# A change to a kernel

A Trainium2 kernel in raw Bass. Each change is traced through the code before it is run; then its result is given, and at the end why.

## The inputs

From the reference program:

~~~python
D_MODEL = 1024
BATCH = 1
SEQ = 512
DEPTH = 1
CHUNK = 64
EPS = 1e-6
ROPE_THETA = 10000.0
N_BRANCH = 3
D_BRANCH = 1024
MLSTM_HEADS = 4
MLSTM_HD = 256
D_MLSTM = MLSTM_HEADS * MLSTM_HD
CONV_W = 4
MLSTM_F_BIAS = 3.0
DSA_HEADS = 8
DSA_HD = 128
D_DSA = DSA_HEADS * DSA_HD
IDX_HEADS = 8
IDX_HD = 64
DSA_TOPK = 256
Q_BLOCK = 128
N_MEM = 256
MEM_HEADS = 4
MEM_HD = 256
D_MEM = MEM_HEADS * MEM_HD
SPLITS = (2 * D_MLSTM, D_MLSTM, 2 * MLSTM_HEADS, D_MLSTM, D_MLSTM,
          D_DSA, D_DSA, D_DSA, D_DSA, IDX_HEADS * IDX_HD, IDX_HD, IDX_HEADS,
          D_MEM, D_MEM, N_BRANCH * D_MODEL)
D_IN = (2 * D_MLSTM + D_MLSTM + 2 * MLSTM_HEADS + D_MLSTM + D_MLSTM
        + 4 * D_DSA + IDX_HEADS * IDX_HD + IDX_HD + IDX_HEADS
        + 2 * D_MEM + N_BRANCH * D_MODEL)
kernel_name = 'hybrid_mlstm_dsa_memxattn_block'
_drawn_inputs = setup_inputs
def setup_inputs(seed: int = 0) -> dict:
    key = jax.random.key(seed)
    ks = jax.random.split(key, 18)
    f32 = jnp.float32
    nrm = lambda k, shape, scale: jax.random.normal(k, shape, f32) * scale
    gain = lambda k, shape: 1.0 + 0.02 * jax.random.normal(k, shape, f32)
    x = jax.random.normal(ks[0], (BATCH, SEQ, D_MODEL), f32)
    mem = jax.random.normal(ks[1], (BATCH, N_MEM, D_MODEL), f32)
    offsets = jax.random.randint(ks[2], (BATCH, 1), 0, 1024, dtype=jnp.int32)
    positions = offsets + jnp.arange(SEQ, dtype=jnp.int32)[None, :]
    gate_off = jnp.array([0.0, MLSTM_F_BIAS], f32)[None, :, None]
    return {
        'x': x,
        'mem': mem,
        'positions': positions,
        'norm_g': gain(ks[3], (DEPTH, D_MODEL)),
        'mem_norm_g': gain(ks[4], (DEPTH, D_MODEL)),
        'w_in': nrm(ks[5], (DEPTH, D_MODEL, D_IN), D_MODEL ** -0.5),
        'conv_w': nrm(ks[6], (DEPTH, CONV_W, 2 * D_MLSTM), CONV_W ** -0.5),
        'conv_b': nrm(ks[7], (DEPTH, 2 * D_MLSTM), 0.01),
        'mlstm_gate_b': gate_off + nrm(ks[8], (DEPTH, 2, MLSTM_HEADS), 0.1),
        'mlstm_norm_g': gain(ks[9], (DEPTH, MLSTM_HEADS, MLSTM_HD)),
        'dsa_q_norm_g': gain(ks[10], (DEPTH, DSA_HD)),
        'dsa_k_norm_g': gain(ks[11], (DEPTH, DSA_HD)),
        'mem_q_norm_g': gain(ks[12], (DEPTH, MEM_HD)),
        'mem_k_norm_g': gain(ks[13], (DEPTH, MEM_HD)),
        'w_mem_kv': nrm(ks[14], (DEPTH, D_MODEL, 2 * D_MEM), D_MODEL ** -0.5),
        'w_branch': nrm(ks[15], (DEPTH, N_BRANCH, D_BRANCH, D_MODEL), D_BRANCH ** -0.5),
        'w_out': nrm(ks[16], (DEPTH, D_MODEL, D_MODEL), D_MODEL ** -0.5),
    }
def setup_inputs(seed=0):
    import zlib
    import numpy as np
    out = dict(_drawn_inputs(seed))
    spreads = {}
    factors = {'norm_g': 6.448,
     'mem_norm_g': 8.0,
     'conv_b': 8.0,
     'mlstm_norm_g': 8.0,
     'dsa_q_norm_g': 8.0,
     'dsa_k_norm_g': 8.0,
     'mem_q_norm_g': 8.0,
     'mem_k_norm_g': 8.0}
    for name, (base, spread) in spreads.items():
        noise = np.random.default_rng([zlib.crc32(name.encode()), seed]).standard_normal(out[name].shape)
        drawn = base * np.exp(spread * noise) if base else spread * noise
        out[name] = __import__('jax').numpy.asarray(drawn.astype(out[name].dtype))
    for name, factor in factors.items():
        out[name] = (out[name] * factor).astype(out[name].dtype)
    return out
~~~

## The kernel

This version passes the check below. Parts that the changes do not touch are left out, as marked.

~~~python
from contextlib import ExitStack
import numpy as np
import concourse.bass as bass
from concourse import mybir
F32 = mybir.dt.float32
F32R = mybir.dt.float32r
I32 = mybir.dt.int32
ALU = mybir.AluOpType
ACT = mybir.ActivationFunctionType
AX = mybir.AxisListType.X
P = 128
S = 512
D = 1024
TT = S // P
KT = D // P
KH = KT // 2
MEM = 256
MT = MEM // P
# ... lines 19 to 24 stand in the diff
M_HEADS, M_HD = 4, 256
TOPK = 128
EPS = 1e-6
# ... lines 28 to 66 left out
KV_PANEL, IDX_PANEL = (0, 1, 2, 4), 3
# ... lines 68 to 71 left out
MS = _plan.take(M_HEADS, 2 * M_HEADS, (M_HEADS,) * 4)
BS = _plan.take(2 * B_HEADS, 6 * B_HEADS, (2 * B_HEADS, 2 * B_HEADS, 2 * B_HEADS, B_HEADS))
AS = _plan.take(3 * A_HEADS, 5 * A_HEADS, (3 * A_HEADS,) * 4)
GB = _plan.take(4, 8, (4,) * 4)
GA = _plan.take(4, 8, (4,) * 4)
# ... lines 77 to 79 left out
        self.eng, self.sem, self.n, self.turn, self.base, self.per = eng, sem, 0, None, 0, 0
# ... lines 81 to 89 left out
        self.turn, self.per, self.base, self.entered = turn, per, self.n - first * per, self.n
# ... lines 91 to 94 left out
        self.turn = None
def hybrid_block(nc, x, mem, positions, norm_g, mem_norm_g, w_in, conv_w, conv_b, mlstm_gate_b,
# ... lines 97 to 99 left out
    with ctx:
        def sb(name, shape, dt=F32):
            return ctx.enter_context(nc.sbuf_tensor(name, shape, dt))
        def sem(name):
            return ctx.enter_context(nc.semaphore(name))
        hT_hi = sb("hT_hi", [P, KT, S], F32R)
        hT_lo = sb("hT_lo", [P, KT, S], F32R)
        w_raw = sb("w_raw", [P, 2, KH, S])
        w_hi = sb("w_hi", [P, 2, KH, S], F32R)
        w_lo = sb("w_lo", [P, 2, KH, S], F32R)
        y_hi = sb("y_hi", [P, KT, S], F32R)
        y_lo = sb("y_lo", [P, KT, S], F32R)
        yF = sb("yF", [P, KT * S])
        merged = sb("merged", [P, KT * S])
        ident = sb("ident", [P, P])
# ... lines 115 to 118 left out
        cols = sb("cols", [P, 92])
# ... lines 120 to 124 left out
        arena = sb("arena", [P, 9216])
        maxrow = sig[0:A_HEADS, 1, :]
        small = sb("small", [P, 192])
# ... lines 128 to 135 stand in the diff
        vec_rows = arena[0:92, 5 * D:5 * D + P]
        gain_rows = arena[:, 7 * D + P:7 * D + 3 * P]
        y_flat = [y[:, :, :].rearrange("p k n -> p (k n)") for y in (y_hi, y_lo)]
        memT_hi, memT_lo = [y[:, 0:KT * MEM].rearrange("p (k n) -> p k n", k=KT) for y in y_flat]
        idx2_hi, idx2_lo = [y[:, KT * MEM:KT * (MEM + I_COLS)].rearrange("p (k n) -> p k n", k=KT) for y in y_flat]
# ... lines 141 to 157 left out
        km_junk = arena[:, 5632:5888]
        kiF = arena[0:I_COLS, 8 * D + 512:9 * D]
        km_raw = merged[:, 2048:4096]
        rows = merged[0:A_HEADS, 0:2048].rearrange("p (r n) -> p r n", r=4)
        kmT = arena[:, 0:2048].rearrange("p (h n) -> p h n", h=M_HEADS)
        vm = arena[:, 2048:4096].rearrange("p (m n) -> p m n", m=MT)
# ... lines 164 to 187 left out
        xss, xrs = small[:, 8:14], small[:, 14:20]
        kss, krs = small[:, 20:28], small[:, 28:36]
# ... lines 190 to 201 left out
        a_den, a_ri, a_ss, a_s = (small2[:, 30 + 4 * j:34 + 4 * j] for j in range(4))
        scratch = small2[0:1, 48:52]
# ... lines 204 to 213 stand in the diff
        w_first_hi, w_first_lo = sem("w_first_hi"), sem("w_first_lo")
        idx2_hi_done, idx2_lo_done = sem("idx2_hi_done"), sem("idx2_lo_done")
        proj_done = [sem(f"proj_done{b}") for b in range(4)]
        bank_empty = [sem(f"bank_empty{b}") for b in range(4)]
        dve_step, act_step, pool_step = sem("dve_step"), sem("act_step"), sem("pool_step")
        consts = sem("consts")
        x_ssq, x_var, x_rstd, x_scaled = sem("x_ssq"), sem("x_var"), sem("x_rstd"), sem("x_scaled")
        x_turned, xT_hi, xT_lo = sem("x_turned"), sem("xT_hi"), sem("xT_lo")
# ... lines 222 to 231 left out
        km_squared, km_var, km_rstd, km_normed = (sem("km_squared"), sem("km_var"),
                                                             sem("km_rstd"), sem("km_normed"))
# ... lines 234 to 237 left out
        m_scaled, m_pturned, m_pcopied, m_vcopied, m_out, m_y = (sem("m_scaled"), sem("m_pturned"), sem("m_pcopied"),
# ... lines 239 to 250 left out
                                                sem("a_ozd"))
        g_merged, ones_set = sem("g_merged"), sem("ones_set")
# ... lines 253 to 258 stand in the diff
        wb = [w_branch[0, j] for j in range(3)]
        def turns_of(eng, steps, n, per, body):
# ... lines 261 to 269 left out
        def _(sp):
            def load(p, parts):
                for kh in range(2):
                    sp.wait_ge(w_lo_done, p * 2 + (kh - 1))
                    at = 0
                    for w, c0, n in parts:
                        sp.dma_start(w_raw[:, kh, :, at:at + n], w_cols(w, kh * KH, c0, n)).then_inc(w_landed[kh], 16)
                        at += n
            def load_half(p, w, c0, kh):
                sp.wait_ge(w_lo_done, p * 2 + kh - 1)
                sp.dma_start(w_raw[:, kh], w_cols(w, kh * KH, c0, 512)).then_inc(w_landed[kh], 16)
# ... lines 281 to 294 stand in the diff
                sp.dma_start(idx2_raw, w_idx2).then_inc(idx2_landed, 16)
                sp.dma_start(vec_rows[0:64, :], conv_w[0].rearrange("j (b n) -> (j b) n", n=P)).then_inc(vec_landed, 16)
                sp.dma_start(vec_rows[64:80, :], conv_b[0].rearrange("(b n) -> b n", n=P)).then_inc(vec_landed, 16)
                sp.dma_start(vec_rows[80:88, :], mlstm_norm_g[0].rearrange("h (b n) -> (h b) n", n=P)).then_inc(vec_landed, 16)
                sp.dma_start(vec_rows[88:90, :], mem_q_norm_g[0].rearrange("(b n) -> b n", n=P)).then_inc(vec_landed, 16)
                sp.dma_start(vec_rows[90:92, :], mem_k_norm_g[0].rearrange("(b n) -> b n", n=P)).then_inc(vec_landed, 16)
# ... lines 301 to 307 stand in the diff
                load(h + MS[0], [(wi, h * M_HD + C_QM, M_HD), (wi, h * M_HD + C_ZM, M_HD)])
            with sp.Fori(0, B_HEADS) as h:
                load(h * 2 + BS[0], [(wi, h * P + (C_QB + c * D), P) for c in range(3)])
                load(h * 2 + (BS[0] + 1), [(wi, h * P + C_ZB, P), (wi, h * P + (C_GATE + 2 * D), P), (wb[2], h * P, P)])
# ... lines 312 to 320 left out
            for t in range(TT):
                sp.dma_start(x_in[:, t], x[0, t * P:(t + 1) * P, :]).then_inc(x_again, 16)
            with sp.Fori(0, 2) as c:
                load(c + OUT[0], [(wo, c * 512, 512)])
            for c in range(2):
                for t in range(TT):
                    sp.wait_ge(bank_empty[t], OUT[2][t] + c + 1)
                    sp.dma_start(out[0, t * P:(t + 1) * P, c * 512:(c + 1) * 512],
                                 x_in[:, t, c * 512:(c + 1) * 512]).then_inc(out_sent, 16)
            sp.wait_ge(out_sent, 16 * 2 * TT)
        @block.tensor
        def _(pe):
# ... lines 333 to 343 stand in the diff
                return ins
            def panel(p, blocks, hooks=None):
                hooks = hooks or {}
                slot = 0
                for kh in range(2):
                    pe.wait_ge(w_lo_done, p * 2 + (kh + 1))
                    for n, (b, used, lhs, rhs, width, before) in enumerate(blocks):
# ... lines 351 to 361 left out
                        elif n == len(blocks) - 1:
                            ins.then_inc(w_used, 1)
# ... lines 364 to 367 left out
            def tokens(pair, t):
                return lambda kh: [lambda k, k0, w=w: w[:, k0 + k, t * P:(t + 1) * P] for w in pair]
            def all_tokens(pair):
                return lambda kh: [lambda k, k0, w=w: w[:, k0 + k, :] for w in pair]
            hT, yT = (hT_hi, hT_lo), (y_hi, y_lo)
# ... lines 373 to 387 stand in the diff
                pe.wait_ge(xT_lo, 9)
                turn(att[2][:, 0:92], vec_rows, ident[0:92, 0:92]).then_inc(vec_turned, 1)
            def ki_transposes():
                pe.wait_ge(bank_empty[NARROW_BANK], 2)
                pe.wait_ge(xT_lo, 10)
# ... lines 393 to 424 left out
            def logit(u):
# ... lines 426 to 434 left out
                mm(att[u % 3][:, 0:n], q, idxT[6][:, 0:n], start=True, stop=False)
                mm(att[u % 3][:, 0:n], q, idxT[7][:, 0:n], start=False, stop=True).then_inc(logits, 1)
# ... lines 437 to 446 stand in the diff
                        for hook in hooks.get(slot, ()):
                            hook()
                        b = 2 * (i % 2) + m
# ... lines 450 to 480 stand in the diff
                pe.wait_ge(xT_lo, 11 + kh)
                ins = products(banks[NARROW_BANK][0:I_COLS, :],
                               [lambda k, k0, w=w: w[:, k0 + k, :] for w in (idx2_hi, idx2_lo)],
                               all_tokens(hT)(kh), kh * KH, kh == 0, kh == 1)
# ... lines 485 to 632 left out
            def a_numerators(h):
                pe.wait_ge(a_atd, h * 4 + 4)
                if isinstance(h, int) and h == 0:
                    pe.wait_ge(ones_set, 1)
                pe.wait_ge(bank_empty[3], h * 3 + (AS[2][3] + 3))
                for t in range(TT):
                    for s in range(t + 1):
                        c = st_off(s) + (t - s) * P
                        ins = mm(att[t][:, 0:A_HD + 1], a_at[:, c:c + P], a_v[:, s, :], start=(s == 0), stop=(s == t))
                    ins.then_inc(a_num, 1)
            def a_turn_h(h):
                pe.wait_ge(a_hnd, h * 4 + 4)
                for e in range(2):
                    for t in range(TT):
                        ins = turn(att[e][:, t * P:(t + 1) * P], a_hn[:, t, e * P:(e + 1) * P], ident[:, :])
                    ins.then_inc(a_turned, 1)
# ... lines 649 to 662 left out
                                            for t in range(TT)])
            def a_spread_max_of(h):
# ... lines 665 to 680 stand in the diff
        @block.scalar
        def _(act):
            A_ = nc.scalar.activation
            steps = Steps(act, act_step)
            def split_hi(p, kh, loads, n, before=None):
                act.wait_ge(w_landed[kh], loads * 16)
                if kh == 1 and before is not None:
                    act.wait_ge(proj_done[before[0]], before[1])
                elif kh == 0 and not (isinstance(p, int) and p == 0):
                    act.wait_ge(w_used, p)
                A_(w_hi[:, kh, :, 0:n], w_raw[:, kh, :, 0:n], ACT.Copy).then_inc(w_hi_done, 1)
            def split_y(src, tiles=range(KT)):
# ... lines 693 to 774 stand in the diff
                    .then_inc(q_high, 1)
            def idx_copy(f):
                n = (2, 3, 4, 5, 6, 7, 0, 1)[f]
                act.wait_ge(idx_turned, n + 1)
                A_(idxT[f], att[(3, 0, 3, 3, 3, 3, 1, 2)[f]][:, :], ACT.Copy).then_inc(idx_copied, 1)
            act.wait_ge(proj_done[NARROW_BANK], 2)
            A_(kiF, banks[NARROW_BANK][0:I_COLS, :], ACT.Copy).then_inc(bank_empty[NARROW_BANK], 1)
# ... lines 782 to 791 left out
            def relus(lo, hi):
                for u in range(lo, hi):
# ... lines 794 to 797 left out
                    A_(relu[:, u % 2, 0:(t + 1) * P], att[u % 3][:, 0:(t + 1) * P], ACT.Relu,
                       scale=I_HD ** -0.5).then_inc(relued, 1)
# ... lines 800 to 833 left out
            def m_evac(h, first):
                for e in range(2):
                    act.wait_ge(proj_done[e], h + (MS[2][e] + 1))
                    if first and e == 0:
                        act.wait_ge(vec_copied, 2)
                        act.wait_ge(km_var, 1)
                    A_(m_qT[:, e, :], banks[e][:, :], ACT.Copy, scale=gqk[:, e:e + 1])
                    ins = A_(m_sq[:, e, :], banks[e][:, :], ACT.Square)
                    ins.then_inc(bank_empty[e], 1)
                for e in range(2):
                    b = 2 + e
                    act.wait_ge(proj_done[b], h + (MS[2][b] + 1))
                    if not first and e == 0:
                        act.wait_ge(m_y, h * 2)
                    A_(m_zs[:, e, :], banks[b][:, :], ACT.Silu).then_inc(bank_empty[b], 1)
            def m_body(h, first, last):
                p = h + MS[0]
                split_hi(p, 1, h * 2 + (MS[1] + 2), 512, (3, h + MS[2][3]))
                if first:
                    for g in range(M_HEADS):
                        act.wait_ge(km_turned, g + 1)
                        A_(kmT[:, g, :], att[g][:, :], ACT.Copy).then_inc(km_ready, 1)
# ... lines 856 to 869 stand in the diff
                    if t == 0:
                        act.wait_ge(b_bias, h + 1)
                    s_t = score[:, off(t):off(t + 1)]
                    A_(s_t, s_t, ACT.Exp, bias=nb[:, t:t + 1], scale=m_ps[:, t:t + 1],
                       accum_out=rsum[:, t:t + 1]).then_inc(b_exp, 1)
            def b_raw_copies(h, first):
                for t in range(TT):
                    act.wait_ge(proj_done[t], h * (2, 2, 2, 1)[t] + (BS[2][t] + 1))
                    if t == 0:
                        if first:
                            act.wait_ge(m_out, 2 * M_HEADS)
# ... lines 881 to 886 stand in the diff
                if first:
                    m_exps(M_HEADS - 1)
                else:
                    b_exps(h - 1)
                split_hi(p + 1, 0, h * 6 + (BS[1] + 6), 384)
# ... lines 892 to 900 stand in the diff
                    split_hi(p + 2, 0, h * 6 + (BS[1] + 9), 384)
                act.wait_ge(proj_done[0], h * 2 + (BS[2][0] + 2))
                if not first:
                    act.wait_ge(b_y, h)
                A_(b_zs, banks[0][:, :], ACT.Silu).then_inc(bank_empty[0], 1)
                act.wait_ge(proj_done[1], h * 2 + (BS[2][1] + 2))
                if not first:
                    act.wait_ge(bank_empty[2], h * 2 + BS[2][2])
                A_(sig[:, 0], banks[1][:, :], ACT.Sigmoid).then_inc(bank_empty[1], 1)
# ... lines 910 to 912 left out
            def a_norm(h):
                act.wait_ge(a_rinv, h + 1)
                for t in range(TT):
                    ins = A_(a_hn[:, t, :], att[t][:, 0:A_HD], ACT.Square, scale=a_ri[:, t:t + 1],
                             accum_out=a_ss[:, t:t + 1])
# ... lines 918 to 999 left out
        def _(dve):
# ... lines 1001 to 1003 left out
            def split_lo(p, kh, n):
                dve.wait_ge(w_hi_done, p * 2 + (kh + 1))
                V.tensor_tensor(w_lo[:, kh, :, 0:n], w_raw[:, kh, :, 0:n], w_hi[:, kh, :, 0:n].bitcast(F32),
                                ALU.subtract).then_inc(w_lo_done, 1)
            def split_y(src, times, tiles=range(KT)):
                for k in tiles:
                    dve.wait_ge(ys_hi, (times - 1) * KT + k + 1)
                    V.tensor_tensor(y_lo[:, k, :], src[:, k * S:(k + 1) * S], y_hi[:, k, :].bitcast(F32),
# ... lines 1012 to 1088 stand in the diff
            dve.wait_ge(vec_copied, 1)
            V.tensor_tensor(gqk[:, :], cols[:, 88:90], cols[:, 90:92], ALU.mult).then_inc(vec_copied, 1)
# ... lines 1091 to 1097 left out
            for part in (TWO_PI_HI, TWO_PI_MID, TWO_PI_LO):
                then(V.scalar_tensor_tensor(ang, turns, -part, ang, ALU.mult, ALU.add))
            then(V.tensor_scalar(turns, ang, float(np.pi / 2), float(-2 * np.pi), ALU.is_gt, ALU.mult))
            then(V.scalar_tensor_tensor(turns, ang, float(np.pi / 2), turns, ALU.add, ALU.add))
# ... lines 1102 to 1111 stand in the diff
                    V.tensor_copy(src32[:, :, half * 32:(half + 1) * 32],
                                  src.rearrange("p t (i two) -> p t i two", two=2)[:, :, :, 0]).then_inc(tabs32, 1)
            def rotate(a, b, src, cos, sin, heads):
                cb = cos.unsqueeze(1).to_broadcast([P, heads, I_HD])
# ... lines 1116 to 1167 left out
            def sums(lo, hi):
                for u in range(lo, hi):
# ... lines 1170 to 1175 left out
                    else:
                        V.scalar_tensor_tensor(acc, r, wi8[:, t, h:h + 1], acc, ALU.mult, ALU.add).then_inc(summed, 1)
# ... lines 1178 to 1180 left out
            rotate_keys()
            gate_in()
# ... lines 1183 to 1190 stand in the diff
            split_lo(KV_PANEL[3], 1, 512)
            q_lows(2)
            sums(4, 14)
            split_lo(MS[0], 0, 512)
# ... lines 1195 to 1198 left out
            def top_round(t):
                row = score[:, off(t):off(t + 1)]
                held()
                then(V.max(top8, row))
                held()
                then(V.match_replace(row, top8, row, TAKEN))
# ... lines 1205 to 1227 left out
            def m_rest(h):
                dve.wait_ge(bank_empty[3], h + (MS[2][3] + 1))
                for e in range(2):
                    dve.wait_ge(m_out, h * 2 + (e + 1))
                    V.tensor_tensor(yF[:, bass.ds(h * (2 * S) + e * S, S)], att[1 + e][:, :], m_zs[:, e, :],
                                    ALU.mult).then_inc(m_y, 1)
            def m_body(h, first, last):
                p = h + MS[0]
                split_lo(p, 1, 512)
                if first:
                    gate_scans()
                else:
# ... lines 1240 to 1246 stand in the diff
                    m_scale_p(h - 1)
                    m_probs(h - 1)
                split_lo(p + 1, 0, 384 if last else 512)
# ... lines 1250 to 1304 left out
            def b_body(h, first, last):
# ... lines 1306 to 1312 left out
                if first:
                    m_scale_p(M_HEADS - 1)
# ... lines 1315 to 1341 stand in the diff
                for b in range(4):
                    dve.wait_ge(proj_done[b], h * 3 + (AS[2][b] + 1))
# ... lines 1344 to 1454 left out
        def _(pool):
# ... lines 1456 to 1508 left out
def kernel(**inputs):
# ... lines 1510 to 1515 left out
    half = B_HD // 2
# ... lines 1517 to 1527 left out
~~~

## The check

Each version is built for the chip and then run in the instruction-level simulator with its race detector on. The run must end, and the outputs must be finite and agree with the reference within bounds. A version can fail by a data race, a semaphore race, a deadlock, NaN or inf, wrong values, a read of memory that it has not written, or a refusal by the build. The simulator fills memory that was never written with NaN and refuses most reads of bytes that still belong to an earlier tile. The race detector takes semaphore waits and drains, with what follows from them, as order. Queue order serves between TensorE's matmuls and transposes, except in the row-tile case below; on another engine it does not order a compute instruction's write after an earlier compute instruction's read, whatever the distance. It also counts as data races, when nothing orders them, two engines on one PSUM bank and 32-partition quadrant, reads included; two matmuls from different row tiles of one tiling mode into one bank and quadrant; and two Pool instructions in which different Q7 cores both read or both write the same 16 partitions, the cores being counted from each operand's start partition. A wait on an engine's compute instruction covers its earlier compute instructions. Most reads of SBUF or PSUM bytes last written under another tensor's name are refused, padding included.

## Change 1, to the kernel above

~~~diff
--- before.py
+++ after.py
@@ -19,6 +19,9 @@
 CONV = 4
 X_TILES = (1, 2, 3, 0)
 TURN_BANK = (0, 1, 0, 1, 2, 3, 0, 1, 2, 3, 0, 1)
+PIECES = ((0, 0, 1), (0, 1, 2), (0, 2, 3), (0, 3, 4), (1, 0, 2), (1, 2, 4), (0, 0, 2), (0, 2, 4))
+LAST_PIECES = {3: 16, 5: 16, 7: 32}
+WARM_TURNS = (8, 5)
 A_HEADS, A_HD = 4, 256
 B_HEADS, B_HD = 8, 128
 I_HEADS, I_HD = 8, 64
@@ -128,8 +131,8 @@
         x_in = yF[:, :].rearrange("p (t n) -> p t n", t=TT)
         mem_in = merged[:, 0:MT * D].rearrange("p (t n) -> p t n", t=MT)
         g_row = arena[:, 0:D]
-        memg_row = arena[0:1, D:2 * D]
-        ones_row = arena[0:1, 5 * D + 2 * P:5 * D + 3 * P]
+        memg_rows = arena[0:KT, D:D + P]
+        memg_col = cols[:, 0:KT]
         x_sc = arena[:, 2 * D:4 * D].rearrange("p (b n) -> p b n", b=2)
         junk = arena[:, 4 * D:5 * D]
         idx2_raw = arena[:, 8 * D - KT * I_COLS:8 * D].rearrange("p (k n) -> p k n", k=KT)
@@ -204,10 +207,11 @@
         banks = [ctx.enter_context(nc.psum_tensor(f"proj{b}", [P, S], F32)) for b in range(4)]
         att = [ctx.enter_context(nc.psum_tensor(f"att{b}", [P, S], F32)) for b in range(4)]
         x_landed = [sem(f"x_landed{t}") for t in range(TT)]
-        mem_landed = [sem(f"mem_landed{m}") for m in range(MT)]
-        g_landed, memg_landed, memg_spread = sem("g_landed"), sem("memg_landed"), sem("memg_spread")
-        first_landed = [sem(f"first_landed{k}") for k in range(KH - 1)]
-        ident_set, ones_row_set = sem("ident_set"), sem("ones_row_set")
+        mem_landed = [sem(f"mem_landed{n}") for n in range(2 * MT)]
+        g_landed, memg_landed, memg_turned = sem("g_landed"), sem("memg_landed"), sem("memg_turned")
+        memg_copied, mem_hi = sem("memg_copied"), sem("mem_hi")
+        piece_landed = [None if j in LAST_PIECES else sem(f"piece_landed{j}") for j in range(len(PIECES))]
+        ident_set = sem("ident_set")
         small_landed, vec_landed, ang_landed = sem("small_landed"), sem("vec_landed"), sem("ang_landed")
         w_landed, idx2_landed = [sem("w_landed0"), sem("w_landed1")], sem("idx2_landed")
         w_hi_done, w_lo_done, w_used = sem("w_hi_done"), sem("w_lo_done"), sem("w_used")
@@ -253,6 +257,10 @@
         ys_hi, ys_lo = sem("ys_hi"), sem("ys_lo")
         x_again, out_sent = sem("x_again"), sem("out_sent")
         block = ctx.enter_context(nc.Block())
+        def pieces_to(j):
+            return sum(1 for i in range(j + 1) if i not in LAST_PIECES)
+        def half_tile(n):
+            return (n % 2, n // 2) if n < 2 * MT else (n // 2, n % 2)
         def w_cols(w, k0, c0, n):
             return w[k0 * P:(k0 + KH) * P, bass.ds(c0, n)].rearrange("(k p) n -> p k n", p=P)
         wi, wkv, wo = w_in[0], w_mem_kv[0], w_out[0]
@@ -281,14 +289,33 @@
             def load_x(tiles):
                 for t in tiles:
                     sp.dma_start(x_in[:, t], x[0, t * P:(t + 1) * P, :]).then_inc(x_landed[t], 16)
-            for m in range(MT):
-                sp.dma_start(mem_in[:, m], mem[0, m * P:(m + 1) * P, :]).then_inc(mem_landed[m], 16)
-            sp.dma_start(w_raw[:, 1], w_cols(wkv, KH, 0, 512)).then_inc(w_landed[1], 16)
+            def load_mem(n):
+                m, half = half_tile(n)
+                at = slice(half * 512, (half + 1) * 512)
+                sp.dma_start(mem_in[:, m, at], mem[0, m * P:(m + 1) * P, at]).then_inc(mem_landed[n], 16)
+            def load_piece(j, c0):
+                kh, k0, k1 = PIECES[j]
+                sp.dma_start(w_raw[:, kh, k0:k1, :], wkv[(kh * KH + k0) * P:(kh * KH + k1) * P, c0:c0 + 512]
+                             .rearrange("(k p) n -> p k n", p=P))\
+                    .then_inc(w_landed[kh] if j in LAST_PIECES else piece_landed[j], 16)
+            load_mem(0)
+            for j in range(4):
+                load_piece(j, 0)
+            load_mem(1)
+            load_mem(2)
+            load_piece(4, 0)
+            load_piece(5, 0)
+            load_mem(3)
+            sp.wait_ge(w_lo_done, 1)
+            load_piece(6, 512)
+            load_piece(7, 512)
             sp.dma_start(g_row, norm_g.partition_broadcast(P)).then_inc(g_landed, 16)
-            load_x(X_TILES[:2])
-            load_half(KV_PANEL[1], wkv, 512, 0)
-            load_x(X_TILES[2:])
+            load_x(X_TILES[:1])
             load_half(KV_PANEL[1], wkv, 512, 1)
+            load_half(KV_PANEL[2], wkv, 2 * 512, 0)
+            load_x(X_TILES[1:3])
+            load_half(KV_PANEL[2], wkv, 2 * 512, 1)
+            load_x(X_TILES[3:])
             with nc.allow_non_contiguous_dma(reason="a few columns of vectors"):
                 sp.dma_start(pos_i, pos_cols).then_inc(ang_landed, 16)
                 sp.dma_start(invf, inv_freq.partition_broadcast(P)).then_inc(ang_landed, 16)
@@ -301,7 +328,6 @@
                 sp.dma_start(gain_rows[:, 0:P], dsa_q_norm_g.partition_broadcast(P)).then_inc(small_landed, 16)
                 sp.dma_start(gain_rows[:, P:2 * P], dsa_k_norm_g.partition_broadcast(P)).then_inc(small_landed, 16)
                 sp.dma_start(gate_b, mlstm_gate_b[0].rearrange("k h -> h k")).then_inc(small_landed, 16)
-            load(KV_PANEL[2], [(wkv, 2 * 512, 512)])
             load(IDX_PANEL, [(wi, C_QI, 512)])
             load(KV_PANEL[3], [(wkv, 3 * 512, 512)])
             with sp.Fori(0, M_HEADS) as h:
@@ -333,11 +359,11 @@
             mm, turn = nc.tensor.matmul, nc.tensor.transpose
             def products(ps, lhs, rhs, k0, first, last, before_k=None, mid=()):
                 for k in range(KH):
-                    if before_k is not None:
-                        pe.wait_ge(*before_k[k])
                     if k == KH // 2:
                         for hook in mid:
                             hook()
+                    if before_k is not None and before_k[k] is not None:
+                        pe.wait_ge(*before_k[k])
                     for j, (a, b) in enumerate(((0, 0), (0, 1), (1, 0))):
                         ins = mm(ps, lhs[a](k, k0), rhs[b](k, k0), start=(first and k == 0 and j == 0),
                                  stop=(last and k == KH - 1 and j == 2))
@@ -373,15 +399,19 @@
             def y_split(times):
                 return [(ys_lo, (times - 1) * KT + (kh + 1) * KH) for kh in range(2)]
             def turn_tile(n):
-                tile, half = n // 2, n % 2
-                pe.wait_ge(x_scaled, n + 1 if n < 2 * MT else MT + tile + 1)
+                tile, half = half_tile(n)
+                if n < 2 * MT:
+                    pe.wait_ge(mem_landed[n], 16)
+                else:
+                    pe.wait_ge(x_scaled, tile - MT + 1)
                 if n in (2, 3):
                     pe.wait_ge(xT_lo, n - 1)
                 if n >= 6:
                     pe.wait_ge(xT_lo, n - 3)
                 for k in range(4):
                     ins = turn(att[TURN_BANK[n]][:, k * P:(k + 1) * P],
-                               x_sc[:, tile % 2, (half * 4 + k) * P:(half * 4 + k + 1) * P], ident[:, :])
+                               (mem_in[:, tile] if n < 2 * MT else x_sc[:, tile % 2])
+                               [:, (half * 4 + k) * P:(half * 4 + k + 1) * P], ident[:, :])
                 ins.then_inc(x_turned, 1)
             def vector_transposes():
                 pe.wait_ge(vec_landed, 16 * 5)
@@ -437,10 +467,10 @@
             def some(call, lo, hi):
                 return [lambda u=u: call(u) for u in range(lo, hi)]
             memT = (memT_hi, memT_lo)
-            def kv_panel(i, hooks, first_k=None):
+            def kv_panel(i, hooks, by_piece=(None, None)):
                 p = KV_PANEL[i]
                 for kh in range(2):
-                    if first_k is None or kh == 1:
+                    if by_piece[kh] is None:
                         pe.wait_ge(w_lo_done, 2 * p + kh + 1)
                     for m in range(MT):
                         slot = 2 * kh + m
@@ -450,31 +480,28 @@
                         if kh == 0:
                             pe.wait_ge(bank_empty[b], KV_BANK_USES[i])
                         if i == 0:
-                            pe.wait_ge(xT_lo, 2 * m + kh + 1)
+                            pe.wait_ge(xT_lo, slot + 1)
                         ins = products(banks[b][:, :], tokens(memT, m)(kh), w_as_rhs(512)(kh), kh * KH, kh == 0, kh == 1,
-                                       first_k if slot == 0 else None, hooks.get(slot + 0.5, ()))
+                                       by_piece[kh] if m == 0 else None, hooks.get(slot + 0.5, ()))
                         if kh == 1:
                             ins.then_inc(proj_done[b], 1)
                         elif m == MT - 1:
                             ins.then_inc(w_used, 1)
-            def busy():
-                mm(att[0][:, :].rearrange("p (k n) -> p k n", k=4), ident[:, :],
-                   ident[:, :].unsqueeze(1).to_broadcast([P, 4, P]), start=True, stop=True)
+            def warm(n):
+                for _ in range(n):
+                    turn(att[3][:, 0:P], ident[:, :], ident[:, :])
             pe.wait_ge(ident_set, 1)
-            busy()
-            pe.wait_ge(ones_row_set, 1)
+            warm(WARM_TURNS[0])
             pe.wait_ge(memg_landed, 16)
-            for half in range(2):
-                mm(att[2 + half][:, :], ones_row, memg_row[:, half * 512:(half + 1) * 512], start=True, stop=True)\
-                    .then_inc(memg_spread, 1)
-            busy()
-            busy()
+            turn(att[2][:, 0:KT], memg_rows, ident[0:KT, 0:KT]).then_inc(memg_turned, 1)
             turn_tile(0)
-            turn_tile(1)
-            kv_panel(0, {1: some(turn_tile, 2, 4), 3: some(turn_tile, 4, 6)},
-                     [(w_first_lo, 1), (w_first_lo, 2), (w_first_lo, 3), (w_lo_done, 1)])
-            kv_panel(1, {1: some(turn_tile, 6, 8), 3: some(turn_tile, 8, 10)})
-            kv_panel(2, {1: some(turn_tile, 10, 12), 2: [vector_transposes]})
+            warm(WARM_TURNS[1])
+            kv_panel(0, {0.5: some(turn_tile, 1, 2), 1: some(turn_tile, 2, 3), 2: some(turn_tile, 3, 4)},
+                     ([(w_first_lo, 1), (w_first_lo, 2), (w_first_lo, 3), (w_lo_done, 1)],
+                      [(w_first_lo, 4), None, (w_lo_done, 2), None]))
+            kv_panel(1, {2: some(turn_tile, 4, 6)}, ([(w_first_lo, 5), None, (w_lo_done, 3), None], None))
+            kv_panel(2, {1: some(turn_tile, 6, 8), 2: some(turn_tile, 8, 10), 3: some(turn_tile, 10, 12),
+                         3.5: [vector_transposes]})
             pe.wait_ge(idx2_lo_done, 1)
             pe.wait_ge(bank_empty[NARROW_BANK], 1)
             for kh in range(2):
@@ -665,16 +692,16 @@
                 pe.wait_ge(a_params, h + 1)
                 a_spread_max(h)
             turns_of(pe, None, A_HEADS, 0, a_body)
-            def gated(sec, j, n, before, hooks=None):
+            def gated(sec, j, order, before, hooks=None):
                 panel(j + sec[0], [(b, j + sec[2][b], w_as_lhs(b * P), all_tokens(hT if b < 2 else yT), S,
-                                    before if b == 2 else None) for b in (2, 3, 0, 1)], hooks)
+                                    before if b == 2 else None) for b in order], hooks)
             g = A_HEADS - 1
-            gated(GB, 0, 0, y_split(2), {1: [lambda: a_numerators(g)], 5: [lambda: a_turn_h(g)]})
+            gated(GB, 0, (2, 3, 0, 1), y_split(2), {1: [lambda: a_numerators(g)], 5: [lambda: a_turn_h(g)]})
             with pe.Fori(1, 4) as j:
-                gated(GB, j, 0, None)
-            gated(GA, 0, 0, y_split(3))
+                gated(GB, j, (2, 3, 0, 1), None)
+            gated(GA, 0, (0, 1, 2, 3), y_split(3))
             with pe.Fori(1, 4) as j:
-                gated(GA, j, 0, None)
+                gated(GA, j, (2, 3, 0, 1), None)
             for c in range(2):
                 panel(OUT[0] + c, [(t, OUT[2][t] + c, tokens(yT, t), w_as_rhs(512), 512,
                                     y_split(4) if c == 0 and t == 0 else None) for t in range(TT)])
@@ -693,82 +720,107 @@
                 for k in tiles:
                     A_(y_hi[:, k, :], src[:, k * S:(k + 1) * S], ACT.Copy).then_inc(ys_hi, 1)
             def square(i):
-                act.wait_ge(mem_landed[i] if i < MT else x_landed[X_TILES[i - MT]], 16)
+                if i < MT:
+                    act.wait_ge(mem_landed[i], 16)
+                    act.wait_ge(mem_landed[MT + i], 16)
+                else:
+                    act.wait_ge(x_landed[X_TILES[i - MT]], 16)
                 if i:
                     act.wait_ge(x_ssq, i)
                 src = mem_in[:, i] if i < MT else x_in[:, X_TILES[i - MT]]
                 A_(junk, src, ACT.Square, accum_out=xss[:, i:i + 1]).then_inc(x_ssq, 1)
-            def turned_at(n):
-                i, half = n // 2, n % 2
-                c = i if i < MT else X_TILES[i - MT]
-                return (slice(None), slice(half * 4, half * 4 + 4), slice(c * P, (c + 1) * P))
+            def mem_high(n):
+                i, half = half_tile(n)
+                if n == 0:
+                    act.wait_ge(memg_copied, 1)
+                act.wait_ge(x_turned, n + 1)
+                for k in range(4):
+                    kk = half * 4 + k
+                    A_(memT_hi[:, kk, i * P:(i + 1) * P], att[TURN_BANK[n]][:, k * P:(k + 1) * P], ACT.Copy,
+                       scale=memg_col[:, kk:kk + 1]).then_inc(mem_hi, 1)
             def high(n):
                 act.wait_ge(x_turned, n + 1)
-                A_((memT_hi if n < 2 * MT else hT_hi)[turned_at(n)],
+                i, half = half_tile(n)
+                c = X_TILES[i - MT]
+                A_(hT_hi[:, half * 4:half * 4 + 4, c * P:(c + 1) * P],
                    att[TURN_BANK[n]][:, :].rearrange("p (k n) -> p k n", k=4), ACT.Copy).then_inc(xT_hi, 1)
-            def first_high(k):
-                act.wait_ge(first_landed[k] if k < KH - 1 else w_landed[0], 16)
-                A_(w_hi[:, 0, k, :], w_raw[:, 0, k, :], ACT.Copy).then_inc(w_first_hi if k < KH - 1 else w_hi_done, 1)
+            def piece_high(j):
+                kh, k0, k1 = PIECES[j]
+                if j in LAST_PIECES:
+                    act.wait_ge(w_landed[kh], LAST_PIECES[j])
+                else:
+                    act.wait_ge(piece_landed[j], 16)
+                if j == 6:
+                    act.wait_ge(w_used, 1)
+                A_(w_hi[:, kh, k0:k1, :], w_raw[:, kh, k0:k1, :], ACT.Copy)\
+                    .then_inc(w_hi_done if j in LAST_PIECES else w_first_hi, 1)
+            def km_square(n):
+                m, h = n // M_HEADS, n % M_HEADS
+                act.wait_ge(bank_empty[2 * (h // 2) + m], 1)
+                if n:
+                    act.wait_ge(km_squared, n)
+                A_(km_junk, km_raw[:, m * D + h * M_HD:m * D + (h + 1) * M_HD], ACT.Square, accum_out=kss[:, n:n + 1])\
+                    .then_inc(km_squared, 1)
             def kv_evac(i, m):
                 b = 2 * (i % 2) + m
                 act.wait_ge(proj_done[b], KV_BANK_USES[i] + 1)
+                if i == 0:
+                    act.wait_ge(x_rstd, m + 1)
                 if i < 2:
-                    for e in range(2):
-                        g = m * M_HEADS + 2 * i + e
-                        A_(km_junk, banks[b][:, e * M_HD:(e + 1) * M_HD], ACT.Square, accum_out=kss[:, g:g + 1])\
-                            .then_inc(km_squared, 1)
-                        act.wait_ge(km_squared, i * 4 + m * 2 + e + 1)
-                    A_(km_raw[:, m * D + i * 512:m * D + (i + 1) * 512], banks[b][:, :], ACT.Copy)\
+                    A_(km_raw[:, m * D + i * 512:m * D + (i + 1) * 512], banks[b][:, :], ACT.Copy, scale=xrs[:, m:m + 1])\
                         .then_inc(bank_empty[b], 1)
                 else:
                     if i == 2 and m == 0:
                         act.wait_ge(x_turned, 12)
-                    A_(vm[:, m, (i - 2) * 512:(i - 1) * 512], banks[b][:, :], ACT.Copy)\
+                    A_(vm[:, m, (i - 2) * 512:(i - 1) * 512], banks[b][:, :], ACT.Copy, scale=xrs[:, m:m + 1])\
                         .then_inc(bank_empty[b], 1)
-            act.dma_start(memg_row, mem_norm_g[0:1, :]).then_inc(memg_landed, 16)
-            for k in range(KH):
-                act.dma_start(w_raw[:, 0, k, :], wkv[k * P:(k + 1) * P, 0:512])\
-                    .then_inc(first_landed[k] if k < KH - 1 else w_landed[0], 16)
+            act.dma_start(memg_rows, mem_norm_g[0].rearrange("(k n) -> k n", n=P)).then_inc(memg_landed, 16)
+            piece_high(0)
+            mem_high(0)
+            piece_high(1)
+            piece_high(2)
+            piece_high(3)
+            mem_high(1)
+            mem_high(2)
+            piece_high(4)
+            piece_high(5)
+            mem_high(3)
+            piece_high(6)
+            piece_high(7)
             square(0)
             square(1)
-            first_high(0)
-            first_high(1)
-            high(0)
-            first_high(2)
-            high(1)
-            first_high(3)
-            split_hi(0, 1, 1, 512)
-            high(2)
-            high(3)
             square(2)
-            square(3)
-            split_hi(1, 0, 2, 512)
             kv_evac(0, 0)
+            kv_evac(0, 1)
+            split_hi(1, 1, 2, 512, (1, 1))
             high(4)
             high(5)
-            split_hi(1, 1, 2, 512, (1, 1))
+            split_hi(2, 0, 3, 512)
+            square(3)
             square(4)
-            square(5)
-            kv_evac(0, 1)
+            kv_evac(1, 0)
+            kv_evac(1, 1)
+            split_hi(2, 1, 3, 512, (3, 1))
             high(6)
             high(7)
-            split_hi(2, 0, 3, 512)
-            kv_evac(1, 0)
+            square(5)
             high(8)
             high(9)
-            split_hi(2, 1, 3, 512, (3, 1))
             act.wait_ge(idx2_landed, 16)
             A_(idx2_hi, idx2_raw, ACT.Copy).then_inc(idx2_hi_done, 1)
-            kv_evac(1, 1)
             high(10)
             high(11)
             split_hi(IDX_PANEL, 0, 4, 512)
             kv_evac(2, 0)
+            for n in range(4):
+                km_square(n)
             split_hi(IDX_PANEL, 1, 4, 512, (1, 2))
             kv_evac(2, 1)
             act.wait_ge(ang_ready, 1)
             A_(sind.rearrange("p t n -> p (t n)"), ang, ACT.Sin).then_inc(sincos, 1)
             A_(cosd.rearrange("p t n -> p (t n)"), turns, ACT.Sin).then_inc(sincos, 1)
+            for n in range(4, 8):
+                km_square(n)
             def q_highs(t):
                 act.wait_ge(qi_rotated, t + 1)
                 A_(q_pair[t][:, :, 0].bitcast(F32R), qi_rot[:, t].rearrange("p (h n) -> p h n", h=I_HEADS), ACT.Copy)\
@@ -856,14 +908,14 @@
                 else:
                     m_exps(h - 1)
                 if last:
-                    split_hi(p + 1, 0, BS[1] + 3, 384)
-                else:
-                    split_hi(p + 1, 0, h * 2 + (MS[1] + 4), 512)
-                m_evac(h, first)
-                if first:
                     act.wait_ge(gate_cols, 1)
                     A_(gcols[:, 1].rearrange("p h t -> p (h t)"), gcols[:, 1].rearrange("p h t -> p (h t)"), ACT.Exp,
                        scale=-1.0).then_inc(em_done, 1)
+                if last:
+                    split_hi(p + 1, 0, BS[1] + 3, 384)
+                else:
+                    split_hi(p + 1, 0, h * 2 + (MS[1] + 4), 512)
+                m_evac(h, first)
             turns_of(act, steps, M_HEADS, 0, m_body)
             def b_exps(h):
                 for t in range(TT):
@@ -881,6 +933,12 @@
                         else:
                             act.wait_ge(b_out, h)
                     A_(b_raw[:, t, :], banks[t][:, 0:384], ACT.Copy).then_inc(bank_empty[t], 1)
+                    if first and t == 1:
+                        act.wait_ge(m_y, 2 * M_HEADS)
+                        act.wait_ge(xT_lo, 2 * (TT + MT))
+                        split_y(yF, range(0, 2))
+                    if first and t == 2:
+                        split_y(yF, range(2, 5))
             def b_body(h, first, last):
                 p = h * 2 + BS[0]
                 split_hi(p, 1, h * 6 + (BS[1] + 3), 384, (3, BS[2][3]) if first else (2, h * 2 + BS[2][2]))
@@ -892,9 +950,7 @@
                 b_raw_copies(h, first)
                 split_hi(p + 1, 1, h * 6 + (BS[1] + 6), 384, (3, h + (BS[2][3] + 1)))
                 if first:
-                    act.wait_ge(m_y, 2 * M_HEADS)
-                    act.wait_ge(xT_lo, 2 * (TT + MT))
-                    split_y(yF)
+                    split_y(yF, range(5, KT))
                 if last:
                     split_hi(p + 2, 0, AS[1] + 2, 512)
                 else:
@@ -1012,77 +1068,79 @@
                                     ALU.subtract).then_inc(ys_lo, 1)
             V.memset(ones[:, :], 1.0)
             V.memset(minus_half[:, :], -0.5).then_inc(consts, 1)
-            V.memset(ones_row, 1.0).then_inc(ones_row_set, 1)
             def variance(i):
                 dve.wait_ge(x_ssq, i + 1)
                 V.tensor_scalar(xss[:, i:i + 1], xss[:, i:i + 1], 1.0 / D, EPS, ALU.mult, ALU.add).then_inc(x_var, 1)
-            def mem_scale(i, half):
-                if half == 0:
-                    dve.wait_ge(x_rstd, i + 1)
-                dve.wait_ge(memg_spread, half + 1)
-                at = slice(half * 512, (half + 1) * 512)
-                V.scalar_tensor_tensor(x_sc[:, i, at], mem_in[:, i, at], xrs[:, i:i + 1], att[2 + half][:, :],
-                                       ALU.mult, ALU.mult).then_inc(x_scaled, 1)
             def x_scale(i):
                 dve.wait_ge(x_rstd, i + 1)
                 if i == MT:
                     dve.wait_ge(g_landed, 16)
-                dve.wait_ge(x_turned, 2 * (i - 1))
+                if i >= MT + 2:
+                    dve.wait_ge(x_turned, 2 * (i - 1))
                 V.scalar_tensor_tensor(x_sc[:, i % 2, :], x_in[:, X_TILES[i - MT]], xrs[:, i:i + 1], g_row,
                                        ALU.mult, ALU.mult).then_inc(x_scaled, 1)
+            def mem_low(n):
+                i, half = half_tile(n)
+                for k in range(4):
+                    kk = half * 4 + k
+                    dve.wait_ge(mem_hi, 4 * n + k + 1)
+                    ins = V.scalar_tensor_tensor(memT_lo[:, kk, i * P:(i + 1) * P], att[TURN_BANK[n]][:, k * P:(k + 1) * P],
+                                                 memg_col[:, kk:kk + 1],
+                                                 memT_hi[:, kk, i * P:(i + 1) * P].bitcast(F32), ALU.mult, ALU.subtract)
+                ins.then_inc(xT_lo, 1)
             def low(n):
-                dve.wait_ge(xT_hi, n + 1)
-                i, half = n // 2, n % 2
-                hi, lo, c = (memT_hi, memT_lo, i) if i < MT else (hT_hi, hT_lo, X_TILES[i - MT])
+                dve.wait_ge(xT_hi, n + 1 - 2 * MT)
+                i, half = half_tile(n)
+                c = X_TILES[i - MT]
                 at = (slice(None), slice(half * 4, half * 4 + 4), slice(c * P, (c + 1) * P))
-                V.tensor_tensor(lo[at], att[TURN_BANK[n]][:, :].rearrange("p (k n) -> p k n", k=4),
-                                hi[at].bitcast(F32), ALU.subtract).then_inc(xT_lo, 1)
-            def first_low(k):
-                if k < KH - 1:
-                    dve.wait_ge(w_first_hi, k + 1)
-                else:
-                    dve.wait_ge(w_hi_done, 1)
-                V.tensor_tensor(w_lo[:, 0, k, :], w_raw[:, 0, k, :], w_hi[:, 0, k, :].bitcast(F32), ALU.subtract)\
-                    .then_inc(w_first_lo if k < KH - 1 else w_lo_done, 1)
+                V.tensor_tensor(hT_lo[at], att[TURN_BANK[n]][:, :].rearrange("p (k n) -> p k n", k=4),
+                                hT_hi[at].bitcast(F32), ALU.subtract).then_inc(xT_lo, 1)
+            def piece_low(j):
+                kh, k0, k1 = PIECES[j]
+                if j in LAST_PIECES:
+                    dve.wait_ge(w_hi_done, 1 + sorted(LAST_PIECES).index(j))
+                else:
+                    dve.wait_ge(w_first_hi, pieces_to(j))
+                V.tensor_tensor(w_lo[:, kh, k0:k1, :], w_raw[:, kh, k0:k1, :], w_hi[:, kh, k0:k1, :].bitcast(F32),
+                                ALU.subtract).then_inc(w_lo_done if j in LAST_PIECES else w_first_lo, 1)
+            dve.wait_ge(memg_turned, 1)
+            V.tensor_copy(memg_col, att[2][:, 0:KT]).then_inc(memg_copied, 1)
+            dve.wait_ge(memg_copied, 1)
+            piece_low(0)
+            mem_low(0)
+            piece_low(1)
+            piece_low(2)
+            piece_low(3)
+            mem_low(1)
+            mem_low(2)
+            piece_low(4)
+            piece_low(5)
+            mem_low(3)
+            piece_low(6)
+            piece_low(7)
             variance(0)
-            mem_scale(0, 0)
             variance(1)
-            mem_scale(0, 1)
-            first_low(0)
-            low(0)
-            first_low(1)
-            mem_scale(1, 0)
-            first_low(2)
-            first_low(3)
-            mem_scale(1, 1)
-            low(1)
-            low(2)
-            split_lo(0, 1, 512)
-            low(3)
             variance(2)
-            variance(3)
             x_scale(2)
-            split_lo(1, 0, 512)
-            x_scale(3)
+            split_lo(1, 1, 512)
             low(4)
             low(5)
-            split_lo(1, 1, 512)
+            split_lo(2, 0, 512)
+            variance(3)
             variance(4)
+            x_scale(3)
+            x_scale(4)
+            split_lo(2, 1, 512)
+            low(6)
+            low(7)
             variance(5)
-            low(6)
-            x_scale(4)
-            low(7)
-            split_lo(2, 0, 512)
             x_scale(5)
             low(8)
             low(9)
-            split_lo(2, 1, 512)
             dve.wait_ge(idx2_hi_done, 1)
             V.tensor_tensor(idx2_lo, idx2_raw, idx2_hi.bitcast(F32), ALU.subtract).then_inc(idx2_lo_done, 1)
             low(10)
             low(11)
-            dve.wait_ge(km_squared, 8)
-            V.tensor_scalar(kss, kss, 1.0 / M_HD, EPS, ALU.mult, ALU.add).then_inc(km_var, 1)
             split_lo(IDX_PANEL, 0, 512)
             dve.wait_ge(vec_turned, 1)
             V.tensor_copy(cols[:, :], att[2][:, 0:92]).then_inc(vec_copied, 1)
@@ -1102,10 +1160,14 @@
             V.tensor_scalar(ang, ang, PI_IN, -PI_IN, ALU.min, ALU.max)
             V.tensor_scalar(turns, turns, PI_IN, -PI_IN, ALU.min, ALU.max).then_inc(ang_ready, 1)
             split_lo(IDX_PANEL, 1, 512)
-            dve.wait_ge(km_rstd, 1)
-            km3 = km_raw.rearrange("p (g n) -> p g n", n=M_HD)
-            V.tensor_tensor(km3, km3, krs.unsqueeze(2).to_broadcast([P, MT * M_HEADS, M_HD]),
-                            ALU.mult).then_inc(km_normed, 1)
+            def km_variance():
+                dve.wait_ge(km_squared, 8)
+                V.tensor_scalar(kss, kss, 1.0 / M_HD, EPS, ALU.mult, ALU.add).then_inc(km_var, 1)
+            def km_norm():
+                dve.wait_ge(km_rstd, 1)
+                km3 = km_raw.rearrange("p (g n) -> p g n", n=M_HD)
+                V.tensor_tensor(km3, km3, krs.unsqueeze(2).to_broadcast([P, MT * M_HEADS, M_HD]),
+                                ALU.mult).then_inc(km_normed, 1)
             dve.wait_ge(sincos, 2)
             for src, src32 in ((cosd, cos32), (sind, sin32)):
                 for half in range(2):
@@ -1183,8 +1245,10 @@
             k_lows()
             rotate_queries(1)
             q_lows(0)
+            km_variance()
             rotate_queries(2)
             q_lows(1)
+            km_norm()
             split_lo(KV_PANEL[3], 0, 512)
             sums(0, 4)
             rotate_queries(3)
@@ -1240,7 +1304,7 @@
                     m_norms(h - 1)
                 tile = 1 if first else 2 if last else 3
                 rounds = 16 if first else 10 if last else 8
-                early = 8 if first else 2
+                early = 6 if first else 2
                 for r in range(early):
                     top_round(tile)
                 if not first:
@@ -1315,27 +1379,30 @@
                     m_probs(M_HEADS - 1)
                 split_lo(p + 1, 0, 384)
                 if first:
+                    for r in range(3):
+                        top_round(2)
                     m_rest(M_HEADS - 1)
-                    for r in range(4):
-                        top_round(2)
+                    top_round(2)
+                    split_y(yF, 1, range(0, 4))
                 else:
                     b_probs(h - 1)
                 split_lo(p + 1, 1, 384)
                 if first:
-                    split_y(yF, 1)
+                    split_y(yF, 1, range(4, KT))
                 else:
                     b_finish(h - 1)
                 b_rotary(h)
                 split_lo(p + 2, 0, 512 if last else 384)
                 dve.wait_ge(b_turned, h * 2 + 2)
                 V.tensor_copy(b_kT, att[1][:, :]).then_inc(b_kcopied, 1)
+                if first:
+                    top_round(2)
                 dve.wait_ge(bank_empty[1], h * 2 + (BS[2][1] + 2))
                 dve.wait_ge(proj_done[2], h * 2 + (BS[2][2] + 2))
                 V.tensor_tensor(merged[:, bass.ds(h * S, S)], banks[2][:, :], sig[:, 0], ALU.mult)\
                     .then_inc(bank_empty[2], 1)
                 if first:
-                    for r in range(2):
-                        top_round(2)
+                    top_round(2)
                     make_masks()
             turns_of(dve, steps, B_HEADS, B_PER, b_body)
             def a_conv_all(h):
~~~

### Trace

1. The hunks, in order.
 - Constants: `PIECES`, `LAST_PIECES`, `WARM_TURNS`.
 - Views: `memg_rows` (arena, 8 partitions) and `memg_col` (`cols[:, 0:8]`) replace `memg_row` and `ones_row`.
 - Semaphores: four `mem_landed`, `memg_turned`, `memg_copied`, `mem_hi`, `piece_landed`.
 - Helpers `pieces_to` and `half_tile`.
 - SP: memory halves, weight pieces into `w_raw`, new load order.
 - PE: `products` hook before its wait; `turn_tile` reads `mem_in` directly; `kv_panel` takes `by_piece`; `warm` writes `att[3]`; new schedule; `gated` takes an order.
 - ACT: `mem_high`, `piece_high`, `km_square`, `kv_evac` scaled by `xrs`; the `em_done` block in `m_body`; `split_y` spread over `b_raw_copies`.
 - DVE: `mem_low`, `piece_low`, later `km_variance` and `km_norm`, other `top_round` counts, split `split_y`.

2. Memory tiles. `half_tile(0..3)` gives (0,0), (1,0), (0,1), (1,1). `load_mem(n)` and `turn_tile(n)` use the same map. `square(1)` waits for `mem_landed[1]` and `mem_landed[3]`, both halves of tile 1. In `kv_panel(0)` slot 2 is kh=1, m=0, and `pe.wait_ge(xT_lo, slot + 1)` asks for 3, which is tile 2 = (0,1). The halves agree.

3. `w_raw` reuse. Does piece 6 overwrite pieces still being read? SP waits for `w_lo_done` 1, given by `piece_low(3)`, after pieces 0 to 2 on DVE. That low waited for `w_hi_done` 1, covering the earlier ACT copies. `w_hi[0]` is rewritten after `act.wait_ge(w_used, 1)`, and `w_lo[0]` only after the resulting `w_first_hi`. Closed.

4. Weight counts. `w_hi_done` goes 1, 2, 3 for pieces 3, 5, 7, and `1 + sorted(LAST_PIECES).index(j)` matches. `pieces_to` for 0,1,2,4,6 gives 1,2,3,4,5, matching the `by_piece` waits. `w_landed[0]` is 16, 32, then 48 for panel 2; `w_landed[1]` is 16, then 32 for panel 1 and 48 for panel 2. `load_half(1, .., 1)` waits for `w_lo_done` 2, the next two for 3 and 4; DVE reaches 4 with `split_lo(1, 1, 512)`. All meet.

5. The start of PE. Slot 0 uses pieces 0 and 1, then the hook turns tile 1 before the wait for piece 2. ACT runs pieces 0 to 3 before `mem_high(1)`, needing nothing of slot 0's end. Slot 1's hook turns tile 2 after `xT_lo` 1; slot 2's turns tile 3 after `xT_lo` 2. `piece_high(6)` waits for `w_used` 1, given at slot 1, which of the `xT_lo` counts needs only 2. No cycle.

6. Gain columns. The transpose of `[8,128]` gives `att[2][:, 0:8]`; DVE copies it into `memg_col` and waits on `memg_copied` before its own scalar reads, a semaphore being one of the cures that the Trainium skill's Vector page gives for a same-engine read of a fresh scalar. ACT waits on it in `mem_high(0)`. `cols` is rewritten after `vec_turned`, and PE reached that after `xT_lo` 9, which covers both engines' reads (`mem_low` waits for every `mem_hi`). The normalising factor, dropped from the tiles, returns as `scale=xrs[:, m:m + 1]` after `x_rstd` m+1. Sound.

7. Banks of `att`. Tile 4 goes to `att[2]`, whose gain columns were read long before `x_scaled` 1. Tile 5 goes to `att[3]`, used before by PE alone. Tile 6 needs `xT_lo` 3, the read of tile 2 in `att[0]`; tile 7 needs 4. `x_scale(4)` waits for `x_turned` 6 (four memory tiles plus tiles 4 and 5), and `x_scale(5)` for 8. `xT_hi` now counts from tile 4, and `low(n)` waits for `n + 1 - 2 * MT`. All agree.

8. Memory keys. `km_square(n)` waits for the bank's `kv_evac`, and `km_variance` for eight squares. ACT issues all eight before the query work, so DVE's later `km_variance` meets them. Pool's order is left out, so where `km_rstd` stands there cannot be checked.

9. The `em_done` hunk in ACT's `m_body`, read with its context. The kept line before the removals is `if last:`, and the removed lines include `if first:`. The result is:
 `if last:` / `act.wait_ge(gate_cols, 1)` / `A_(gcols[:, 1]..., ACT.Exp, scale=-1.0).then_inc(em_done, 1)`, followed by a second `if last:` with `split_hi(p + 1, 0, BS[1] + 3, 384)`.
 The exponential for all four heads thus ran in trip 0 and now runs only in trip h=3.

10. Who needs it sooner? DVE builds the gates in trip 0 with `gate_scans()`, and in trips 1 to 3 works on head h-1: `m_norms(h - 1)`, `m_scale_p(h - 1)`, `m_probs(h - 1)`. The column is exp(-m) of each head, the mLSTM's denominator floor, so head 0's normalisation needs it in trip 1 if it reads it there. The bodies holding the `em_done` wait are left out; a consumer in `m_norms` is inferred from the single once-only increment over `h t`.

11. Can ACT reach trip 3 without head 0's result? In trip 1 `m_evac(1, False)` has `act.wait_ge(m_y, h * 2)`, that is 2. `m_y` comes from DVE's `m_rest(0)`, after `m_out` 1 and 2, the finished, turned output of head 0. If DVE waits for `em_done` before normalising head 0, ACT stands at `m_y` 2 in trip 1 while the increment lies in trip 3. Neither moves: a closed cycle on every schedule. Without such a wait, but with such a read in these trips, heads 0 to 2 would be floored with m in place of exp(-m), giving wrong values or a race.

12. `b_raw_copies`. With h=0, t=1, ACT waits for `m_y` 8; DVE's `m_rest(3)` needs `m_out` 8, which ACT had already awaited at t=0, and `bank_empty[3]`, from the last `m_evac`. Tiles 0-1, 2-4 and 5-7 make eight `ys_hi`, and DVE's 0-3 and 4-7 match. No cycle.

13. `top_round` counts. `b_body` first: 3 + 1 + 1 + 1 = 6, before 4 + 2 = 6. In `m_body` `early` drops from 8 to 6 with `rounds` still 16; the rest loop is left out.

14. `gated` order. GA's first panel visits 0,1,2,3, and `before` stays tied to `b == 2`, so `y_split(3)` is still met before the first yT read in each half. Closed.

15. Weighing. The prologue closes everywhere it is printed. The moved `em_done` block is the fault: its increment falls in the last trip of `m_body`, while ACT's trip 1 waits for head 0's output, which likely needs it. A hang is forecast, met in trip 1. Wrong values would follow only if the unseen consumer did not wait.

Verdict before the run: it deadlocks (chance of passing: 8 in 100).

### Result

The version failed with a data race.

~~~text
PsumBankConflict: PSUM bank conflict (core 0): DVE READ(att0) and the earlier Activation READ(att0) both use PSUM bank 4, partitions 0-31, and nothing orders them: the earlier instruction is Activation instruction #6 and engine DVE is only synchronized with Activation instructions through #3.
Prior Instruction I-3872 : ACT Activation out=[dt.float32r@y_hi_set+768:[[4096, 128], [1, 128]]] in=[dt.float32@att0_set+384:[[512, 128], [1, 128]], 0, dt.float32@cols_set+3:[[92, 128], [1, 1]], 0] func=ActivationFunctionType.Copy  update:S[mem_hi]++1
Current Instruction I-4749 : DVE TensorScalarPtr wait:S[mem_hi]>=1 out=[dt.float32r@y_lo_set:[[4096, 128], [1, 128]]] in=[dt.float32@att0_set:[[512, 128], [1, 128]], dt.float32@cols_set:[[92, 128], [1, 1]], dt.float32@y_hi_set:[[4096, 128], [1, 128]]] op0=AluOpType.mult reverse0=False op1=AluOpType.subtract reverse1=False apply_transpose=False is_tensor_scalar_addr=False is_scalar_tensor_tensor=True is_tensor_tensor_scan=False negate_second_output=False 
~~~

## Trying a fix

DVE's first `mem_low(0)` read of `att0` waits for `mem_hi` 1, which orders ACT only through #3, the copy for k=0. The earlier ACT instruction #6, at `att0` column 384 and gain column 3, is the copy for k=3; both read bank 4, partitions 0-31. Disjoint columns do not help: the Trainium skill's PSUM page counts reads colliding per bank and quadrant. The added `dve.wait_ge(mem_hi, 4 * n + k + 1)` set it off, for all four tiles. DVE must wait for the tile's fourth copy, 4n+4; this wait cures every tile. The run stopped before steps 9 to 11 could be tested: `em_done` moved to the last trip, while head 0 likely needs it in trip 1. The block returns to trip 0 after `m_evac`, whose order passed.

~~~diff
--- before.py
+++ after.py
@@ -909,12 +909,12 @@
                     m_exps(h - 1)
                 if last:
+                    split_hi(p + 1, 0, BS[1] + 3, 384)
+                else:
+                    split_hi(p + 1, 0, h * 2 + (MS[1] + 4), 512)
+                m_evac(h, first)
+                if first:
                     act.wait_ge(gate_cols, 1)
                     A_(gcols[:, 1].rearrange("p h t -> p (h t)"), gcols[:, 1].rearrange("p h t -> p (h t)"), ACT.Exp,
                        scale=-1.0).then_inc(em_done, 1)
-                if last:
-                    split_hi(p + 1, 0, BS[1] + 3, 384)
-                else:
-                    split_hi(p + 1, 0, h * 2 + (MS[1] + 4), 512)
-                m_evac(h, first)
             turns_of(act, steps, M_HEADS, 0, m_body)
             def b_exps(h):
@@ -1084,5 +1084,5 @@
                 for k in range(4):
                     kk = half * 4 + k
-                    dve.wait_ge(mem_hi, 4 * n + k + 1)
+                    dve.wait_ge(mem_hi, 4 * n + 4)
                     ins = V.scalar_tensor_tensor(memT_lo[:, kk, i * P:(i + 1) * P], att[TURN_BANK[n]][:, k * P:(k + 1) * P],
                                                  memg_col[:, kk:kk + 1],
~~~

ACT issues the four copies of a tile without waiting for DVE's low parts, so waiting for 4, 8, 12 and 16 adds no cycle, and each bank then has one reader at a time. The exponential stands where the passing kernel had it. The main remaining risk is the later `km_variance` against Pool's unseen order, and the reused `km_junk` columns. A pass is more likely than not. Chance of passing: 72 in 100.

The patched version failed with a data race.

~~~text
RaceCondition: Single-core race (core 0)
WRITE(w_hi) without proper synchronization with prior op READ(w_hi) which is PE instruction #4217, but this WRITE is only synchronized with PE instructions through #4215.
Prior Instruction I-3512 :  PE Matmult out=[dt.float32@proj2_set:[[512, 128], [1, 512]]] in=[dt.float32r@y_lo_set+2048:[[4096, 128], [1, 512]], dt.float32r@w_hi_set+2304:[[4096, 128], [1, 128]]] start_tensor_calc=False stop_tensor_calc=False tile_size=(128, 128) tile_position=(0, 0) 
Current Instruction I-4681 : ACT Activation wait:S[proj_done1]>=R[Activation_tmp_4678] out=[dt.float32r@w_hi_set+2048:[[4096, 128], [1, 2048]]] in=[dt.float32@w_raw_set+2048:[[4096, 128], [1, 2048]], 0, 1, 0] func=ActivationFunctionType.Copy  update:S[w_hi_done]++1
~~~

### A second try, on top of the first

The first fault is gone: the run is past `mem_low`, and another that it hid shows. The PE read #4217 writes `proj2` from `y_lo`+2048 and `w_hi`+2304: half kh=1, tile k=0, bank 2. The ACT copy overwrites that half from +2048 after a wait on `proj_done1`, which covers PE only through #4215. So bank 2 ran just after bank 1, which among the gated panels happens only in `gated(GA, 0, (0, 1, 2, 3), y_split(3))`. The next panel's split, in left-out ACT lines, likely counts bank 1 as last, as the other gated panels have it. The repair must end on bank 1; (0, 2, 3, 1) does so, still starting on an hT bank and taking `y_split(3)` at bank 2, before bank 3.

~~~diff
--- before.py
+++ after.py
@@ -700,5 +700,5 @@
             with pe.Fori(1, 4) as j:
                 gated(GB, j, (2, 3, 0, 1), None)
-            gated(GA, 0, (0, 1, 2, 3), y_split(3))
+            gated(GA, 0, (0, 2, 3, 1), y_split(3))
             with pe.Fori(1, 4) as j:
                 gated(GA, j, (2, 3, 0, 1), None)
~~~

With bank 1 last in kh=1, its `proj_done` covers every earlier PE read of `w_hi` in that half, and the DVE and SP reuse of `w_lo` and `w_raw` follows from it. Each bank keeps its counts and `w_used` still comes at the last block of kh=0, so no wait is added. The remaining risk is a consumer in left-out lines that relies on the panel's order, or a later fault in the output panels. That risk looks small. Chance of passing: 88 in 100.

The patched version passed the check.

The run confirms that both races are gone under the check; nothing was run on a chip. The waits for a tile's fourth copy and bank 1 in last place cure them. Bank 1 no longer goes before the `y_split(3)` wait. The second try says that bank 2 runs just after bank 1 in that panel alone; in the order (2, 3, 0, 1) it also does so from one half to the next. What sets that panel apart is that both run in this order inside half kh=1, so bank 1's `proj_done` comes before bank 2's reads of that half. Its "must end on bank 1" is too strict as well: a split that waits for bank 3, which ended the changed panel, would also be ordered, but that wait stands in left-out lines. Moving the `em_done` block back rested on left-out lines: no run tested it alone, so it gives up that line of the change without a shown fault.

## Why change 1 failed

Before the change `low(n)` waited for one copy of the whole bank; the change made four copies of it for the memory tiles and let DVE in after the first.

A wait on one bank's `proj_done` covers PE only up to that bank's last matmul, so before an overwrite of `w_hi[:, 1]`, which every bank's matmuls read in half kh=1, the bank waited for has to end the panel. The old gated panels all ended on bank 1.

On the chip the first race could give wrong results (not run): the PSUM page measured ScalarE reads beside VectorE reads raising `PSUM_COLLISION`, with colliding readers mostly getting wrong data.

The trace in hindsight. Step 6 met the pair and passed over it: it used "`mem_low` waits for every `mem_hi`" only to protect `cols`. It never asked what ACT was reading in `att[TURN_BANK[n]]` while the per-k wait let DVE in. Step 7 checked bank reuse between tiles and PE, not ACT against DVE inside one tile. The printed contrast was at hand: `high(n)` is one activation over the whole bank, and `low(n)` waits for it.

Step 14 called the `gated` order closed after checking `y_split(3)` alone. It did not ask which bank ends the panel, although the printed `split_hi` waits for one bank's `proj_done` before it rewrites `w_hi[:, 1]`. The second run shows that this was a fault too.

Steps 9 to 11 forecast a hang from the `em_done` move. The reading of the diff in step 9 is right, but step 10 inferred a consumer in trip 1 from left-out lines, and the cycle of step 11 holds only if DVE waits there, as that step says. Step 15 nevertheless called the block the fault, and the verdict forecast a deadlock; the run failed with a data race. No run showed that hang, and the patched version, with the block moved back, cannot confirm it. The weighing in step 15, that the prologue "closes everywhere it is printed", is false.

To carry over. When a whole-bank evacuation is split into slices with a semaphore step per slice, check whether two engines can be in the same PSUM bank and quadrant at once, reading or writing. Waiting for the matching slice is not enough, even when both only read. When the order of a panel's banks changes, check which bank's completion the later overwrites of a buffer that every bank reads wait for, and whether it still covers every bank's reads: for instance, that bank stays last, or the wait moves to the bank that now ends the panel.
